# A change to a kernel

A Trainium2 kernel in Tile. Each change is traced through the code before it is run; then its result is given, and at the end why.

## The inputs

From the reference program:

~~~python
D_MODEL = 1024
BATCH = 1
SEQ = 128
DEPTH = 1
DEC_BATCH = 1
DEC_SEQ = 1024
PAST_LEN = 128
GRID_W = 64
N_ATT_HEADS = 8
DIFF_HEAD_DIM = 64
V_HEAD_DIM = 2 * DIFF_HEAD_DIM
QK_WIDTH = N_ATT_HEADS * 2 * DIFF_HEAD_DIM
D_ATT = N_ATT_HEADS * V_HEAD_DIM
D_LRU = 1024
N_LRU_BLOCKS = 8
LRU_BLOCK = D_LRU // N_LRU_BLOCKS
CONV_WIDTH = 4
LRU_C = 8.0
D_MIX = D_ATT + D_LRU
SPLITS = (QK_WIDTH, 2 * QK_WIDTH, 2 * QK_WIDTH + D_ATT, 2 * QK_WIDTH + 2 * D_ATT, 2 * QK_WIDTH + 2 * D_ATT + D_LRU)
D_IN_TOTAL = 2 * QK_WIDTH + 2 * D_ATT + 2 * D_LRU
ROPE_BASE = 10000.0
Q_BLOCK = 128
EPS = 1e-6
kernel_name = "hybrid_diffattn_rglru_prefix_step"
_drawn_inputs = setup_inputs
def setup_inputs(seed: int = 0) -> dict:
    key = jax.random.key(seed)
    ks = jax.random.split(key, 32)
    f32 = jnp.float32
    nrm = lambda k, s, sc: jax.random.normal(k, s, f32) * sc
    a0 = jax.random.uniform(ks[20], (DEPTH, 2, D_LRU), f32, 0.9, 0.999)
    s0 = a0 ** (1.0 / LRU_C)
    return {
        "x_prompt": nrm(ks[0], (BATCH, SEQ, D_MODEL), 1.0),
        "x_sample": nrm(ks[1], (DEC_BATCH, DEC_SEQ, D_MODEL), 1.0),
        "cache_k": nrm(ks[2], (DEC_BATCH, DEPTH, PAST_LEN, N_ATT_HEADS, 2 * DIFF_HEAD_DIM), 1.0),
        "cache_v": nrm(ks[3], (DEC_BATCH, DEPTH, PAST_LEN, N_ATT_HEADS, V_HEAD_DIM), 1.0),
        "state_lru": nrm(ks[4], (DEC_BATCH, DEPTH, 2, D_LRU), 0.5),
        "c": nrm(ks[5], (DEC_BATCH, D_MODEL), 1.0),
        "c_ctx": nrm(ks[6], (D_MODEL,), 1.0),
        "w_ada": nrm(ks[7], (DEPTH, D_MODEL, 3 * D_MODEL), 0.5 * D_MODEL ** -0.5),
        "b_ada": nrm(ks[8], (DEPTH, 3 * D_MODEL), 0.02),
        "g_pre": 1.0 + nrm(ks[9], (DEPTH, D_MODEL), 0.02),
        "w_in": nrm(ks[10], (DEPTH, D_MODEL, D_IN_TOTAL), D_MODEL ** -0.5),
        "lambda_q1": nrm(ks[11], (DEPTH, DIFF_HEAD_DIM), 0.1),
        "lambda_k1": nrm(ks[12], (DEPTH, DIFF_HEAD_DIM), 0.1),
        "lambda_q2": nrm(ks[13], (DEPTH, DIFF_HEAD_DIM), 0.1),
        "lambda_k2": nrm(ks[14], (DEPTH, DIFF_HEAD_DIM), 0.1),
        "g_subln": 1.0 + nrm(ks[15], (DEPTH, V_HEAD_DIM), 0.02),
        "conv_w": nrm(ks[16], (DEPTH, CONV_WIDTH, D_LRU), CONV_WIDTH ** -0.5),
        "conv_b": nrm(ks[17], (DEPTH, D_LRU), 0.02),
        "w_rgate": nrm(ks[18], (DEPTH, 2, N_LRU_BLOCKS, LRU_BLOCK, LRU_BLOCK), LRU_BLOCK ** -0.5),
        "b_rgate": nrm(ks[19], (DEPTH, 2, D_LRU), 0.02),
        "w_igate": nrm(ks[21], (DEPTH, 2, N_LRU_BLOCKS, LRU_BLOCK, LRU_BLOCK), LRU_BLOCK ** -0.5),
        "b_igate": nrm(ks[22], (DEPTH, 2, D_LRU), 0.02),
        "lru_lambda": jnp.log(s0) - jnp.log1p(-s0),
        "w_out": nrm(ks[23], (DEPTH, D_MIX, D_MODEL), D_MIX ** -0.5),
        "g_post": 1.0 + nrm(ks[24], (DEPTH, D_MODEL), 0.02),
    }
def setup_inputs(seed=0):
    import zlib
    import numpy as np
    out = dict(_drawn_inputs(seed))
    spreads = {}
    factors = {'cache_k': 8.0,
     'cache_v': 8.0,
     'state_lru': 3.653,
     'g_pre': 2.991,
     'lambda_q1': 3.533,
     'lambda_k1': 8.0,
     'lambda_q2': 8.0,
     'lambda_k2': 8.0,
     'g_subln': 26.343,
     'b_rgate': 8.0,
     'b_igate': 7.495,
     'g_post': 22.65}
    for name, (base, spread) in spreads.items():
        noise = np.random.default_rng([zlib.crc32(name.encode()), seed]).standard_normal(out[name].shape)
        drawn = base * np.exp(spread * noise) if base else spread * noise
        out[name] = __import__('jax').numpy.asarray(drawn.astype(out[name].dtype))
    for name, factor in factors.items():
        out[name] = (out[name] * factor).astype(out[name].dtype)
    return out
~~~

## The kernel

This version passes the check below. Parts that the changes do not touch are left out, as marked.

~~~python
from contextlib import ExitStack
import numpy as np
import concourse.bass as bass
import concourse.tile as tile
from concourse import mybir
from concourse._compat import with_exitstack
from concourse.masks import make_identity
F32 = mybir.dt.float32
F32R = mybir.dt.float32r
F16 = mybir.dt.float16
I32 = mybir.dt.int32
AF = mybir.ActivationFunctionType
ALU = mybir.AluOpType
AX = mybir.AxisListType
PSUM = bass.MemoryType.PSUM
DRAM = bass.MemoryType.DRAM
P = 128
D = 1024
KT = D // P
NH = 8
HD = 64
CTX = 128
LAT = 1024
T = CTX + LAT
# ... lines 25 to 31 stand in the diff
EPS = 1e-6
# ... lines 33 to 39 stand in the diff
    ("b_igate", 16), ("lru_lambda", 16), ("state_lru", 16), ("g_subln", 1), ("cond", 16),
]
VEC_OFF = {}
_o = 0
for _n, _w in VEC_LAYOUT:
    VEC_OFF[_n] = (_o, _o + _w)
    _o += _w
NVEC = _o
@with_exitstack
def hybrid_step_kernel(ctx: ExitStack, tc: tile.TileContext, io):
    nc = tc.nc
    V, S, G, PE = nc.vector, nc.scalar, nc.gpsimd, nc.tensor
    const = ctx.enter_context(tc.tile_pool(name="const", bufs=1))
    dr = ctx.enter_context(tc.tile_pool(name="dr", bufs=1, space=DRAM))
    def f(ap):
        return ap.bitcast(F32)
    def move(out, in_):
        nc.sync.dma_start(out=f(out), in_=f(in_))
    def split_lo(eng, lo, val, hi):
        eng.tensor_tensor(out=lo, in0=val, in1=f(hi), op=ALU.subtract)
    def mm3(out, lh, ll, rh, rl, start, stop):
        PE.matmul(out, lhsT=lh, rhs=rh, start=start, stop=False)
        PE.matmul(out, lhsT=lh, rhs=rl, start=False, stop=False)
        PE.matmul(out, lhsT=ll, rhs=rh, start=False, stop=stop)
    qs = [dr.tile([P, 3, T], F32R, name=f"qs{h}") for h in range(NH)]
    ks = [dr.tile([P, 2, T], F32R, name=f"ks{h}") for h in range(NH)]
    vs = [dr.tile([P, 9, 2 * P], F32, name=f"vs{i}") for i in range(NH // 2)]
    kcs = dr.tile([P, 2, NH, P], F32R, name="kcs")
    sgs = [dr.tile([P, T], F32, name=f"sgs{h}") for h in range(NH)]
    mix = [dr.tile([P, 2, T], F32R, name=f"mix{i}") for i in range(2 * KT)]
    gate_d = dr.tile([2, D], F32, name="gate_d")
    rst_d = [dr.tile([1, T], F32, name=f"rst{h}") for h in range(NH)]
    vec = const.tile([P, NVEC], F32, name="vec")
    nc.sync.dma_start(out=vec, in_=io["vecs"])
# ... lines 74 to 79 left out
    G.memset(onesf, 1.0)
    ones = const.tile([P, P], F32R, name="ones")
    V.tensor_copy(out=ones, in_=onesf)
    vmx = const.tile([P, NH, 10], F32, name="vmx")
    sgv = const.tile([P, NH], F32, name="sgv")
    epsh = const.tile([P, NH], F32, name="epsh")
    lamv = const.tile([P, 4, HD], F32, name="lamv")
    nc.sync.dma_start(out=lamv, in_=io["lamv"].to_broadcast([P, 4, HD]))
    lprod = const.tile([P, 2, HD], F32, name="lprod")
    V.tensor_tensor(out=lprod, in0=lamv[:, 0::2, :], in1=lamv[:, 1::2, :], op=ALU.mult)
    lsum = const.tile([P, 2], F32, name="lsum")
    V.tensor_reduce(out=lsum, in_=lprod, axis=AX.X, op=ALU.add)
    lexp = const.tile([P, 2], F32, name="lexp")
    S.activation(out=lexp, in_=lsum, func=AF.Exp)
    lam = const.tile([P, 1], F32, name="lam")
    V.tensor_tensor(out=lam, in0=lexp[:, 0:1], in1=lexp[:, 1:2], op=ALU.subtract)
    V.tensor_scalar(out=lam, in0=lam, scalar1=LAM_INIT, scalar2=None, op0=ALU.add)
    nsc = const.tile([P, 1], F32, name="nsc")
    V.tensor_scalar(out=nsc, in0=lam, scalar1=-1.0, scalar2=None, op0=ALU.mult)
    V.tensor_tensor(out=nsc, in0=nsc, in1=lam, op=ALU.max)
    V.tensor_scalar(out=nsc, in0=nsc, scalar1=1.0, scalar2=None, op0=ALU.max)
    V.reciprocal(out=nsc, in_=nsc)
    V.tensor_scalar(out=nsc, in0=nsc, scalar1=SC, scalar2=None, op0=ALU.mult)
    fac = const.tile([P, 2], F32, name="fac")
    V.tensor_copy(out=fac[:, 0:1], in_=nsc)
    V.scalar_tensor_tensor(out=fac[:, 1:2], in0=lam, scalar=-1.0, in1=nsc, op0=ALU.mult, op1=ALU.mult)
    epsk = const.tile([P, 1], F32, name="epsk")
    V.tensor_tensor(out=epsk, in0=nsc, in1=nsc, op=ALU.mult)
    V.tensor_scalar(out=epsk, in0=epsk, scalar1=EPS, scalar2=None, op0=ALU.mult)
    gsub = const.tile([P, 1], F32, name="gsub")
    V.tensor_scalar(out=gsub, in0=vcol("g_subln"), scalar1=1.0 - LAM_INIT, scalar2=None, op0=ALU.mult)
    epsc = const.tile([P, 1], F32, name="epsc")
    G.memset(epsc, EPS)
# ... lines 113 to 117 left out
    with ExitStack() as pa:
        psa = pa.enter_context(tc.tile_pool(name="psa", bufs=1, space=PSUM))
        def big(name):
            return psa.tile([P, 3, 512], F32, tag="big", name=name)
        def small(name):
            return psa.tile([P, 512], F32, tag="small", name=name, bufs=5)
        hp = pa.enter_context(tc.tile_pool(name="hp", bufs=1))
        hTh = [hp.tile([P, T], F32R, name=f"hTh{k}") for k in range(KT)]
        hTl = [hp.tile([P, T], F32R, name=f"hTl{k}") for k in range(KT)]
        wp = pa.enter_context(tc.tile_pool(name="wp", bufs=2))
        def load_w(pair):
            raw = wp.tile([P, 2, KT, P], F32, tag="wraw", name=f"wraw{pair}")
            nc.sync.dma_start(out=raw, in_=io["w_in"][2 * pair:2 * pair + 2].rearrange("m p k c -> p m k c"))
            hi = wp.tile([P, 2, KT, P], F32R, tag="whi", name=f"whi{pair}")
            lo = wp.tile([P, 2, KT, P], F32R, tag="wlo", name=f"wlo{pair}")
            for m in range(2):
                V.tensor_copy(out=hi[:, m], in_=raw[:, m])
                split_lo(G, lo[:, m], raw[:, m], hi[:, m])
            return hi, lo
        def inproj(w, m, name):
            hi, lo = w
            accs = []
            for j in range(NCH):
                acc = small(f"{name}_{j}")
                accs.append(acc[:, :CH])
                for k in range(KT):
                    mm3(acc[:, :CH], hi[:, m, k], lo[:, m, k],
                        hTh[k][:, j * CH:(j + 1) * CH], hTl[k][:, j * CH:(j + 1) * CH],
                        k == 0, k == KT - 1)
            return accs
        with ExitStack() as st:
            sp = st.enter_context(tc.tile_pool(name="sp", bufs=1))
            sw = st.enter_context(tc.tile_pool(name="sw", bufs=2))
            ca, cb = VEC_OFF["cond"]
            sig = sp.tile([P, KT, 2], F32, name="sig")
            S.activation(out=sig, in_=vec[:, ca:cb].rearrange("p (k w) -> p k w", w=2), func=AF.Sigmoid)
# ... lines 154 to 158 left out
            split_lo(V, csl, cs, csh)
            xt = [sp.tile([P, T], F32, name=f"xt{k}") for k in range(KT)]
            for k in range(KT):
                nc.sync.dma_start(out=xt[k], in_=io["xT"][:, k])
            ssq = big("ssq")
            for k in range(KT):
                sq = sw.tile([P, T], F32, tag="sq", name=f"sq{k}", bufs=1)
                S.activation(out=sq, in_=xt[k], func=AF.Square)
# ... lines 167 to 174 left out
            rt = sw.tile([P, T], F32, tag="sq", name="rt", bufs=1)
            S.activation(out=rt.rearrange("p (j c) -> p j c", j=NCH), in_=ssq[:, :, :CH], func=AF.Sqrt,
                         scale=1.0 / D, bias=epsc)
            rb = sp.tile([P, T], F32, name="rb")
            V.reciprocal(out=rb, in_=rt)
            nt = sw.tile([P, T], F32, tag="sq", name="nt", bufs=1)
# ... lines 181 to 188 left out
            def mod_block(col):
                acc = small(f"mod{col}")
# ... lines 191 to 266 left out
        with ExitStack() as lr:
            lp = lr.enter_context(tc.tile_pool(name="lp", bufs=1, reuse_waits="tile"))
# ... lines 269 to 275 left out
            for pr in range(NH // 2):
                wx = load_w(16 + pr)
                wg = load_w(20 + pr)
                for m in range(2):
                    n = 2 * pr + m
                    acc = inproj(wx, m, f"xacc{n}")
# ... lines 282 to 304 left out
                    for d in range(2):
                        for kind, bname in ((0, "b_rgate"), (2, "b_igate")):
# ... lines 307 to 312 left out
                            S.activation(out=gs.rearrange("p (j c) -> p j c", j=3), in_=ga[:, :, :UC], func=AF.Sigmoid,
                                         bias=vec[:, b0:b0 + 1])
                            gates[d, kind] = gs
                    aa, ww = [], []
                    for d in range(2):
                        sidx = 8 * d + n
                        a_ = lp.tile([P, UW], F32, tag="a", name=f"a{n}_{d}", bufs=2)
                        S.activation(out=a_, in_=gates[d, 0], func=AF.Exp, scale=spn[:, sidx:sidx + 1])
                        S.activation(out=gates[d, 0], in_=gates[d, 0], func=AF.Tanh, scale=spp[:, sidx:sidx + 1])
                        w_ = lp.tile([P, UW], F32, tag="w", name=f"w{n}_{d}", bufs=2)
                        V.tensor_tensor(out=w_, in0=a_, in1=a_, op=ALU.mult)
                        V.scalar_tensor_tensor(out=w_, in0=w_, scalar=1.0, in1=gates[d, 0], op0=ALU.add, op1=ALU.mult)
                        i_ = gates[d, 2]
                        G.tensor_tensor(out=i_, in0=i_, in1=u, op=ALU.mult)
                        aa.append(a_)
                        ww.append(w_)
                    for d in range(2):
                        S.activation(out=ww[d], in_=ww[d], func=AF.Sqrt)
                    for d in range(2):
# ... lines 332 to 336 left out
                        c0, c1 = 0, CTX
                        l0, l1 = ULAT, ULAT + LAT
                        step = 1 if d == 0 else -1
                        for b0, b1, init in ((c0, c1, 0.0), (l0, l1, st_)):
                            V.tensor_tensor_scan(out=h_[:, b0:b1][:, ::step], data0=a_[:, b0:b1][:, ::step],
                                                 data1=i_[:, b0:b1][:, ::step], initial=init, op0=ALU.mult, op1=ALU.add)
                        e0 = c1 - 1 if d == 0 else 0
                        V.tensor_copy(out=stout[:, sidx:sidx + 1], in_=h_[:, e0:e0 + 1])
                    hf, hb = ww
                    gacc = inproj(wg, m, f"gacc{n}")
                    sg = lp.tile([P, T], F32, tag="sg", name=f"lsg{n}")
                    for j in range(NCH):
                        c = slice(j * CH, (j + 1) * CH)
                        S.activation(out=sg[:, c], in_=gacc[j], func=AF.Sigmoid)
                        V.tensor_tensor(out=sg[:, c], in0=gacc[j], in1=sg[:, c], op=ALU.mult)
                    mh = lp.tile([P, T], F32R, tag="a", name=f"lmh{n}", bufs=2)
                    ml = lp.tile([P, T], F32R, tag="a", name=f"lml{n}", bufs=2)
                    for a, b, o in ((0, CTX, 0), (CTX, T, ULAT - CTX)):
                        V.tensor_tensor(out=hf[:, a + o:b + o], in0=hf[:, a + o:b + o], in1=hb[:, a + o:b + o], op=ALU.add)
                        V.tensor_tensor(out=sg[:, a:b], in0=sg[:, a:b], in1=hf[:, a + o:b + o], op=ALU.mult)
                    V.tensor_copy(out=mh, in_=sg)
                    split_lo(G, ml, sg, mh)
                    move(out=mix[KT + n][:, 0], in_=mh)
                    move(out=mix[KT + n][:, 1], in_=ml)
            nc.sync.dma_start(out=io["o_state"], in_=stout)
        with ExitStack() as qk:
            qp = qk.enter_context(tc.tile_pool(name="qp", bufs=2, reuse_waits="tile"))
            cosT = qp.tile([P, LAT], F32, name="cosT", bufs=1)
            sinT = qp.tile([P, LAT], F32, name="sinT", bufs=1)
            nc.sync.dma_start(out=cosT, in_=io["rope"][0])
            nc.sync.dma_start(out=sinT, in_=io["rope"][1])
            swap = [(i + 16) % 32 for i in range(32)]
            for pr in range(NH // 2):
                for which in range(2):
                    w = load_w(4 * which + pr)
                    for m in range(2):
                        h = 2 * pr + m
                        acc = inproj(w, m, f"qk{which}_{h}")
                        t_ = qp.tile([P, T], F32, tag="qf", name=f"qf{which}_{h}")
                        for j in range(NCH):
                            S.activation(out=t_[:, j * CH:(j + 1) * CH], in_=acc[j], func=AF.Copy,
                                         scale=1.0 if which else HD ** -0.5)
                        if which == 1:
                            tp = small(f"ktp{h}")
                            PE.transpose(tp[:, :P], t_[:, :CTX], ident)
                            ko = qp.tile([P, P], F32, tag="ko", name=f"ko{h}")
                            S.copy(out=ko, in_=tp[:, :P])
                            nc.sync.dma_start(out=io["o_k"][:, h * P:(h + 1) * P], in_=ko)
                        lat = t_[:, CTX:]
                        rs = qp.tile([P, LAT], F32, tag="rs", name=f"rs{which}_{h}", bufs=1)
# ... lines 387 to 389 left out
                        V.tensor_tensor(out=lat, in0=lat, in1=rs, op=ALU.add)
                        hi = qp.tile([P, T], F32R, tag="qhi", name=f"qhi{which}_{h}")
                        lo = qp.tile([P, T], F32R, tag="qlo", name=f"qlo{which}_{h}")
                        S.copy(out=hi, in_=t_)
                        split_lo(G, lo, t_, hi)
                        if which == 0:
                            for m2 in range(2):
                                for r in (slice(0, 64), slice(64, 128)):
                                    move(out=qs[h][r, m2], in_=hi[64 * m2:64 * m2 + 64])
                            move(out=qs[h][:, 2], in_=lo)
                        else:
                            move(out=ks[h][0:64, 0], in_=hi[0:64])
                            move(out=ks[h][64:128, 0], in_=lo[0:64])
                            move(out=ks[h][0:64, 1], in_=lo[64:128])
                            move(out=ks[h][64:128, 1], in_=hi[64:128])
                w = load_w(8 + pr)
                for t in range(T // P):
                    acc = small(f"v{pr}_{t}")
                    a3 = acc[:, :2 * P].rearrange("p (m c) -> p m c", m=2)
                    for k in range(KT):
                        mm3(a3, hTh[k][:, t * P:(t + 1) * P], hTl[k][:, t * P:(t + 1) * P],
                            w[0][:, :, k], w[1][:, :, k], k == 0, k == KT - 1)
                    vf = qp.tile([P, 2 * P], F32, tag="vf", name=f"vf{pr}_{t}", bufs=3)
                    S.copy(out=vf, in_=acc[:, :2 * P])
                    if t == 0:
                        nc.sync.dma_start(out=io["o_v"][:, 2 * pr * P:(2 * pr + 2) * P], in_=vf)
                    V.tensor_reduce(out=vmx[:, 2 * pr:2 * pr + 2, t], in_=vf.rearrange("p (m c) -> p m c", m=2), axis=AX.X,
                                    op=ALU.max, apply_absolute_value=True)
                    nc.sync.dma_start(out=vs[pr][:, t], in_=vf)
            vm = qp.tile([P, NH], F32, name="vm", bufs=1)
            V.tensor_reduce(out=vm, in_=vmx, axis=AX.X, op=ALU.max)
            tp = small("vmt")
            PE.transpose(tp[0:NH, :P], vm, ident)
            vr = qp.tile([NH, 1], F32, name="vr", bufs=1)
            V.tensor_reduce(out=vr, in_=tp[0:NH, :P], axis=AX.X, op=ALU.max)
            V.tensor_scalar(out=vr, in0=vr, scalar1=2.0 ** -100, scalar2=None, op0=ALU.max)
            V.tensor_scalar(out=vr.bitcast(I32), in0=vr.bitcast(I32), scalar1=0x7F800000, scalar2=None, op0=ALU.bitwise_and)
            V.reciprocal(out=vr, in_=vr)
            vb = qp.tile([NH, P], F32, name="vb", bufs=1)
            V.tensor_scalar(out=vb, in0=onesf[0:NH], scalar1=vr, scalar2=VSC, op0=ALU.mult, op1=ALU.mult)
            tp = small("vmt2")
            PE.transpose(tp[:, 0:NH], vb, ident[0:NH, 0:NH])
            V.tensor_copy(out=sgv, in_=tp[:, 0:NH])
            V.tensor_tensor(out=epsh, in0=sgv, in1=sgv, op=ALU.mult)
            V.tensor_scalar(out=epsh, in0=epsh, scalar1=epsk, scalar2=None, op0=ALU.mult)
        kp = ctx.enter_context(tc.tile_pool(name="kp", bufs=2, side="right", reuse_waits="tile"))
        with tc.tile_pool(name="gp", bufs=2, reuse_waits="tile") as gpool:
            for pr in range(NH // 2):
                w = load_w(12 + pr)
                for m in range(2):
                    h = 2 * pr + m
                    acc = inproj(w, m, f"ga_{h}")
                    sg = gpool.tile([P, T], F32, tag="sg", name=f"sg{h}")
                    for j in range(NCH):
                        c = slice(j * CH, (j + 1) * CH)
                        S.activation(out=sg[:, c], in_=acc[j], func=AF.Sigmoid)
# ... lines 446 to 598 stand in the diff
            dst = io["o_p"] if t == 0 else io["o_s"][(t - 1) * P:t * P]
            nc.sync.dma_start(out=xr, in_=src)
            o_ = acc_o[t]
            sq = tp_.tile([P, D], F32, tag="fsq", name=f"fsq{t}")
            ss = tp_.tile([P, 1], F32, tag="ss", name=f"ss{t}")
            S.activation(out=sq, in_=o_, func=AF.Square, accum_out=ss)
            rt = tp_.tile([P, 1], F32, tag="rt", name=f"frt{t}")
            S.activation(out=rt, in_=ss, func=AF.Sqrt, scale=1.0 / D, bias=epsc)
            r0 = tp_.tile([P, 1], F32, tag="r0", name=f"r0{t}")
            V.reciprocal(out=r0, in_=rt)
            V.tensor_scalar(out=ss, in0=ss, scalar1=1.0 / D, scalar2=EPS, op0=ALU.mult, op1=ALU.add)
            V.tensor_tensor(out=ss, in0=ss, in1=r0, op=ALU.mult)
            V.scalar_tensor_tensor(out=ss, in0=ss, scalar=-0.5, in1=r0, op0=ALU.mult, op1=ALU.mult)
            V.scalar_tensor_tensor(out=r0, in0=ss, scalar=1.5, in1=r0, op0=ALU.add, op1=ALU.mult)
# ... lines 613 to 620 stand in the diff
    inv = (np.float32(10000.0) ** (-np.arange(nf, dtype=np.float32) * np.float32(2.0) / np.float32(half))).astype(np.float32)
    t = np.arange(LAT)
    row = (t // GRID_W).astype(np.float32)
    col = (t % GRID_W).astype(np.float32)
    tab = np.zeros((2, P, LAT), np.float32)
    for p in range(P):
        d = p % HD
        pos = row if d < half else col
        ang = pos * inv[d % nf]
        tab[0, p] = np.cos(ang)
        tab[1, p] = np.sin(ang) * np.float32(-1.0 if (d % half) < nf else 1.0)
    return tab
_OUTS = [("o_p", (CTX, D)), ("o_s", (LAT, D)), ("o_k", (CTX, D)), ("o_v", (CTX, D)), ("o_state", (P, 16))]
def _layouts(inputs):
    a = {k: np.asarray(v) for k, v in inputs.items()}
    fm = lambda v, n: v.reshape(n, P).T
    cond = np.stack([a["c"].reshape(KT, P), a["c_ctx"].reshape(KT, P)], axis=1).reshape(2 * KT, P).T
    parts = {
        "b_ada": fm(a["b_ada"], 24), "g_pre": fm(a["g_pre"], 8), "conv_w": fm(a["conv_w"], 32),
        "conv_b": fm(a["conv_b"], 8), "b_rgate": fm(a["b_rgate"], 16), "b_igate": fm(a["b_igate"], 16),
        "lru_lambda": fm(a["lru_lambda"], 16), "state_lru": fm(a["state_lru"], 16),
        "g_subln": fm(a["g_subln"], 1), "cond": cond,
    }
    xp, xs = a["x_prompt"].reshape(CTX, D), a["x_sample"].reshape(LAT, D)
    xT = np.concatenate([xp, xs], axis=0).T.reshape(KT, P, T).transpose(1, 0, 2)
    out = {
        "vecs": np.concatenate([parts[n] for n, _ in VEC_LAYOUT], axis=1),
        "lamv": np.stack([a["lambda_q1"], a["lambda_k1"], a["lambda_q2"], a["lambda_k2"]], axis=1).reshape(1, 4, HD),
        "rope": _rope_tables(),
        "xT": xT,
        "x_prompt": xp,
        "x_sample": xs,
        "w_ada": a["w_ada"].reshape(D, 3 * D),
        "b_gate": a["b_ada"].reshape(1, 3 * D)[:, 2 * D:],
        "g_post": a["g_post"].reshape(1, D),
        "w_in": a["w_in"].reshape(KT, P, 48, P).transpose(2, 1, 0, 3),
        "cache_kT": a["cache_k"].reshape(CTX, NH, P).transpose(2, 1, 0),
        "cache_v": a["cache_v"].reshape(CTX, D),
        "w_rgate": a["w_rgate"].reshape(2, NH, P, P),
        "w_igate": a["w_igate"].reshape(2, NH, P, P),
        "w_out": a["w_out"].reshape(2 * D, D),
    }
    return {k: np.ascontiguousarray(v) for k, v in out.items()}
def kernel(**inputs):
# ... lines 665 to 669 left out
    arrays, io = {}, {}
    for name, arr in host.items():
        arrays[f"in_{name}_dram"] = arr
        io[name] = nc.dram_tensor(f"in_{name}_dram", arr.shape, mybir.dt.from_np(arr.dtype), kind="ExternalInput").ap()
    for name, shape in _OUTS:
        io[name] = nc.dram_tensor(f"out_{name}_dram", shape, F32, kind="ExternalOutput").ap()
    with _tile.TileContext(nc) as tc:
        hybrid_step_kernel(tc, io)
    r = _run(nc, [arrays], core_ids=[0]).results[0]
    got = {name: r[f"out_{name}_dram"] for name, _ in _OUTS}
    state = np.ascontiguousarray(got["o_state"].T.reshape(1, 1, 2, D))
    return (got["o_p"].reshape(1, CTX, D), got["o_s"].reshape(1, LAT, D),
            got["o_k"].reshape(1, 1, CTX, NH, P), got["o_v"].reshape(1, 1, CTX, NH, P), state)
~~~

## The check

Each version is built for the chip and then run in the instruction-level simulator with its race detector on. The run must end, and the outputs must be finite and agree with the reference within bounds. A version can fail by a data race, a semaphore race, a deadlock, NaN or inf, wrong values, a read of memory that it has not written, or a refusal by the build. The simulator fills memory that was never written with NaN and refuses most reads of bytes that still belong to an earlier tile. Tile gives a tile its slot at its first write; tiles of one tag take their slots in the order in which the code first writes them, while other ready work may be reordered; a deadlock over slots is found when the kernel is built.

## Change 1, to the kernel above

~~~diff
--- before.py
+++ after.py
@@ -25,7 +25,7 @@
 CH = 384
 NCH = T // CH
 KEYS = CTX + LAT
-NQ = LAT // P
+NT = T // P
 UW = 1158
 UC = UW // 3
 ULAT = 130
@@ -33,7 +33,6 @@
 SC = 4096.0
 LAM_INIT = 0.2
 GRID_W = 64
-HP = 480
 VSC = 2.0 ** 14
 VEC_LAYOUT = [
     ("b_ada", 24), ("g_pre", 8), ("conv_w", 32), ("conv_b", 8), ("b_rgate", 16),
@@ -446,153 +445,271 @@
                         V.tensor_tensor(out=sg[:, c], in0=acc[j], in1=sg[:, c], op=ALU.mult)
                     nc.sync.dma_start(out=sgs[h], in_=sg)
     with ExitStack() as pb:
-        psb_stack = ExitStack()
-        psb = psb_stack.enter_context(tc.tile_pool(name="psb", bufs=2, space=PSUM))
+        psb = pb.enter_context(tc.tile_pool(name="psb", bufs=2, space=PSUM))
+        op = pb.enter_context(tc.tile_pool(name="op", bufs=1, reuse_waits="tile"))
+        acc_o = [op.tile([P, D], F32, name=f"acc{t}") for t in range(NT)]
+        pb.enter_context(tc.manual_schedule())
         def big(name):
             return psb.tile([P, 3, 512], F32, tag="big", name=name)
-        def small(name, tag="pv"):
+        def small(name, tag):
             return psb.tile([P, 512], F32, tag=tag, name=name, bufs=1)
-        op = pb.enter_context(tc.tile_pool(name="op", bufs=1, reuse_waits="tile"))
-        acc_o = [op.tile([P, D], F32, name=f"acc{t}") for t in range(T // P)]
-        def out_group(first, kts, last):
-            wts = []
-            for kt in kts:
-                wr = op.tile([P, D], F32, tag="wor", name=f"wor{kt}", bufs=1)
-                nc.sync.dma_start(out=wr, in_=io["w_out"][kt * P:(kt + 1) * P])
-                wh = op.tile([P, D], F32R, tag="woh", name=f"woh{kt}", bufs=4)
-                wl = op.tile([P, D], F32R, tag="wol", name=f"wol{kt}", bufs=4)
-                S.copy(out=wh, in_=wr)
-                split_lo(G, wl, wr, wh)
-                wts.append((wh, wl))
-            for t in range(T // P):
-                lt = op.tile([P, 4, 2, P], F32R, tag="lt", name=f"lt{kts[0]}_{t}", bufs=2)
-                for i, kt in enumerate(kts):
-                    move(out=lt[:, i], in_=mix[kt][:, :, t * P:(t + 1) * P])
-                for half in range(2):
-                    po = small(f"po{kts[0]}_{t}_{half}", "po")
-                    for i in range(len(kts)):
-                        mm3(po, lt[:, i, 0], lt[:, i, 1], wts[i][0][:, half * 512:(half + 1) * 512],
-                            wts[i][1][:, half * 512:(half + 1) * 512], i == 0, i == len(kts) - 1)
-                    dst = acc_o[t][:, half * 512:(half + 1) * 512]
-                    if first:
-                        S.copy(out=dst, in_=po)
-                    else:
-                        V.tensor_tensor(out=dst, in0=dst, in1=po, op=ALU.add)
-                if last:
-                    finish(t)
+        wts = {}
+        def load_wo(kt):
+            wr = op.tile([P, D], F32, tag="wor", name=f"wor{kt}")
+            nc.sync.dma_start(out=wr, in_=io["w_out"][kt * P:(kt + 1) * P])
+            wh = op.tile([P, D], F32R, tag="woh", name=f"woh{kt}", bufs=4)
+            wl = op.tile([P, D], F32R, tag="wol", name=f"wol{kt}", bufs=4)
+            S.copy(out=wh, in_=wr)
+            split_lo(G, wl, wr, wh)
+            wts[kt] = (wh, wl)
+        lts = {}
+        def load_lt(g, t):
+            lt = op.tile([P, 4, 2, P], F32R, tag="lt", name=f"lt{g}_{t}", bufs=2)
+            for i in range(4):
+                move(out=lt[:, i], in_=mix[4 * g + i][:, :, t * P:(t + 1) * P])
+            lts[g, t] = lt
+        def out_mms(po, g, t, half):
+            lt = lts[g, t]
+            c = slice(half * 512, (half + 1) * 512)
+            for i in range(4):
+                wh, wl = wts[4 * g + i]
+                mm3(po, lt[:, i, 0], lt[:, i, 1], wh[:, c], wl[:, c], i == 0, i == 3)
+        def out_evac(po, first, t, half):
+            dst = acc_o[t][:, half * 512:(half + 1) * 512]
+            if first:
+                S.copy(out=dst, in_=po)
+            else:
+                V.tensor_tensor(out=dst, in0=dst, in1=po, op=ALU.add)
+        tiles = [(h, i) for h in range(NH) for i in range(NT)]
+        NTL = len(tiles)
+        kts, vts, qts, ots, st = {}, {}, {}, {}, {}
         with ExitStack() as at:
             kb = at.enter_context(tc.tile_pool(name="kb", bufs=1, reuse_waits="tile"))
-            for h in range(NH):
-                kt_ = kp.tile([P, 2, T + CTX], F32R, tag="kt", name=f"kt{h}")
-                move(out=kt_[:, :, 0:T], in_=ks[h])
-                move(out=kt_[:, :, T:], in_=kcs[:, :, h])
+            def load_k(h):
+                kts[h] = kp.tile([P, 2, T + CTX], F32R, tag="kt", name=f"kt{h}")
+                move(out=kts[h][:, :, 0:T], in_=ks[h])
+                move(out=kts[h][:, :, T:], in_=kcs[:, :, h])
+            def load_v(h):
                 vraw = kb.tile([P, 10, P], F32, tag="vraw", name=f"vraw{h}")
                 nc.sync.dma_start(out=vraw[:, 0:9], in_=vs[h // 2][:, :, (h % 2) * P:(h % 2 + 1) * P])
                 nc.sync.dma_start(out=vraw[:, 9], in_=io["cache_v"][:, h * P:(h + 1) * P])
-                vt = kb.tile([P, 2, 10, P], F16, tag="vt", name=f"vt{h}", bufs=2)
+                vts[h] = (vraw, kb.tile([P, 2, 10, P], F16, tag="vt", name=f"vt{h}", bufs=2))
+            def split_v(h):
+                vraw, vt = vts[h]
                 S.activation(out=vt[:, 0], in_=vraw, func=AF.Copy, scale=sgv[:, h:h + 1])
                 V.scalar_tensor_tensor(out=vt[:, 1], in0=vraw, scalar=sgv[:, h:h + 1], in1=vt[:, 0], op0=ALU.mult,
                                        op1=ALU.subtract)
-                ot = kb.tile([P, T], F32, tag="ot", name=f"ot{h}", bufs=2)
-                for grp in range(5):
-                    if grp == 0:
-                        qw, nq, key0, nk, q0 = CTX, 1, 0, CTX, 0
+            def geom(i):
+                if i == NT - 1:
+                    return 0, CTX, 0
+                return CTX, KEYS, CTX + i * P
+            def load_q(h, i):
+                w = P if i == NT - 1 else 2 * P
+                q0 = geom(i)[2]
+                qt = kp.tile([P, 3, 256], F32R, tag="qt", name=f"qt{h}_{i}")
+                move(out=qt[:, :, :w], in_=qs[h][:, :, q0:q0 + w])
+                for j in range(w // P):
+                    qts[h, i + j] = qt[:, :, j * P:(j + 1) * P]
+            def scores(n, mp):
+                h, i = tiles[n]
+                key0, nk, _ = geom(i)
+                if mp == 0:
+                    st[n] = {"mx": kb.tile([P, 2], F32, tag="mx", name=f"mx{n}", bufs=4),
+                             "sm": kb.tile([P, 2], F32, tag="sm", name=f"sm{n}", bufs=4)}
+                d = st[n]
+                w_ = min(CH, nk)
+                sps = big(f"s{n}_{mp}")
+                rows = slice(64 * mp, 64 * mp + 64)
+                qt, kt_ = qts[h, i], kts[h]
+                for j in range(nk // w_):
+                    c = slice(key0 + j * w_, key0 + (j + 1) * w_)
+                    PE.matmul(sps[:, j, :w_], lhsT=qt[:, mp], rhs=kt_[:, mp, c], start=True, stop=False)
+                    PE.matmul(sps[:, j, :w_], lhsT=qt[rows, 2], rhs=kt_[rows, mp, c], start=False, stop=True)
+                sv = sps[:, :nk // w_, :w_]
+                V.tensor_reduce(out=d["mx"][:, mp:mp + 1], in_=sv, axis=AX.XY, op=ALU.max, negate=True)
+                e_ = kp.tile([P, KEYS], F32, tag=f"e{mp}", name=f"e{n}_{mp}")
+                S.activation(out=e_[:, :nk].rearrange("p (j c) -> p j c", c=w_), in_=sv, func=AF.Exp,
+                             bias=d["mx"][:, mp:mp + 1], accum_out=d["sm"][:, mp:mp + 1])
+                d["e", mp] = e_[:, :nk]
+            def recip(n):
+                d = st[n]
+                d["rc"] = kb.tile([P, 2], F32, tag="rc", name=f"rc{n}", bufs=4)
+                V.reciprocal(out=d["rc"], in_=d["sm"])
+            def combine(n):
+                d = st[n]
+                h, i = tiles[n]
+                nk = geom(i)[1]
+                rc, e0, e1 = d["rc"], d["e", 0], d["e", 1]
+                V.tensor_tensor(out=rc, in0=rc, in1=fac, op=ALU.mult)
+                V.tensor_scalar(out=e0, in0=e0, scalar1=rc[:, 0:1], scalar2=None, op0=ALU.mult)
+                V.scalar_tensor_tensor(out=e1, in0=e1, scalar=rc[:, 1:2], in1=e0, op0=ALU.mult, op1=ALU.add)
+                a16 = kp.tile([P, 2, KEYS], F16, tag="a16", name=f"a16_{n}")
+                S.copy(out=a16[:, 0, :nk], in_=e1)
+                G.tensor_tensor(out=a16[:, 1, :nk], in0=e1, in1=a16[:, 0, :nk], op=ALU.subtract)
+                d["t16"] = kb.tile([P, 2, NT, P], F16, tag="t16", name=f"t16_{n}", bufs=4)
+                d["a16"] = a16
+            def transposes(n, part):
+                d = st[n]
+                nk = geom(tiles[n][1])[1]
+                nc.sync.dma_start_transpose(out=d["t16"][:, part, :nk // P], in_=d["a16"][:, part, :nk])
+            def pv(n):
+                h, i = tiles[n]
+                _, nk, q0 = geom(i)
+                if i == 0:
+                    ots[h] = kb.tile([P, T], F32, tag="ot", name=f"ot{h}", bufs=2)
+                vt, t16 = vts[h][1], st[n]["t16"]
+                acc = small(f"pv{n}", "pv")
+                for j in range(nk // P):
+                    vj = 0 if i == NT - 1 else j + 1
+                    mm3(acc[:, :P], vt[:, 0, vj], vt[:, 1, vj], t16[:, 0, j], t16[:, 1, j], j == 0, j == nk // P - 1)
+                S.copy(out=ots[h][:, q0:q0 + P], in_=acc[:, :P])
+                del st[n]
+            def head_end(h):
+                ot = ots[h]
+                d = {}
+                def squares():
+                    sq = kb.tile([P, T], F32, tag="x1", name=f"osq{h}")
+                    S.activation(out=sq, in_=ot, func=AF.Square)
+                    d["sqs"] = kb.tile([P, 2, T], F32R, tag="y1", name=f"osqs{h}")
+                    V.tensor_copy(out=d["sqs"][:, 0], in_=sq)
+                    split_lo(G, d["sqs"][:, 1], sq, d["sqs"][:, 0])
+                    d["row"] = kb.tile([1, T], F32, tag="x2", name=f"row{h}")
+                def sums(j):
+                    c = slice(j * CH, (j + 1) * CH)
+                    so = small(f"so{h}_{j}", "pv")
+                    for i in range(2):
+                        PE.matmul(so[0:2, :CH], lhsT=ones[:, 0:2], rhs=d["sqs"][:, i, c], start=i == 0, stop=i == 1)
+                    S.copy(out=d["row"][:, c], in_=so[0:1, :CH])
+                    if j == NCH - 1:
+                        d["xc"] = kb.tile([P, NT], F32, tag="xc", name=f"xc{h}")
+                        nc.sync.dma_start(out=d["xc"], in_=d["row"])
+                yi = kb.tile([P, NT], I32, tag="yi", name=f"yi{h}")
+                y_ = kb.tile([P, NT], F32, tag="y_", name=f"y_{h}")
+                tt = kb.tile([P, NT], F32, tag="tt", name=f"tt{h}")
+                def newton(k):
+                    xc = d["xc"]
+                    src = yi.bitcast(F32) if k < 7 else y_
+                    if k == 0:
+                        V.tensor_scalar(out=xc, in0=xc, scalar1=1.0 / P, scalar2=epsh[:, h:h + 1], op0=ALU.mult, op1=ALU.add)
+                    elif k == 1:
+                        V.tensor_scalar(out=yi, in0=xc.bitcast(I32), scalar1=1, scalar2=None, op0=ALU.logical_shift_right)
+                    elif k == 2:
+                        V.tensor_scalar(out=yi, in0=yi, scalar1=-1, scalar2=0x5F3759DF, op0=ALU.mult, op1=ALU.add)
+                    elif k == 3:
+                        V.tensor_scalar(out=xc, in0=xc, scalar1=-0.5, scalar2=None, op0=ALU.mult)
+                    elif k % 3 == 1:
+                        V.tensor_tensor(out=tt, in0=src, in1=src, op=ALU.mult)
+                    elif k % 3 == 2:
+                        V.tensor_tensor(out=tt, in0=tt, in1=xc, op=ALU.mult)
                     else:
-                        qw, nq, key0, nk, q0 = 256, 2, CTX, KEYS, CTX + (grp - 1) * 256
-                    nt_ = nk // P
-                    w_ = min(CH, nk)
-                    qt = kp.tile([P, 3, 256], F32R, tag="qt", name=f"qt{h}_{grp}")
-                    move(out=qt[:, :, :qw], in_=qs[h][:, :, q0:q0 + qw])
-                    t16 = kb.tile([P, 2, 2, 9, P], F16, tag="t16", name=f"t16{h}_{grp}", bufs=2)
-                    for qi in range(nq):
-                        nm = f"{h}_{grp}_{qi}"
-                        qc = slice(qi * P, (qi + 1) * P)
-                        mx = kb.tile([P, 2], F32, tag="mx", name=f"mx{nm}", bufs=4)
-                        sm = kb.tile([P, 2], F32, tag="sm", name=f"sm{nm}", bufs=4)
-                        es = []
-                        with tc.high_priority(offset=HP):
-                            for mp in range(2):
-                                sps = big(f"s{nm}_{mp}")
-                                rows = slice(64 * mp, 64 * mp + 64)
-                                for j in range(nk // w_):
-                                    c = slice(key0 + j * w_, key0 + (j + 1) * w_)
-                                    PE.matmul(sps[:, j, :w_], lhsT=qt[:, mp, qc], rhs=kt_[:, mp, c], start=True, stop=False)
-                                    PE.matmul(sps[:, j, :w_], lhsT=qt[rows, 2, qc], rhs=kt_[rows, mp, c],
-                                              start=False, stop=True)
-                                sv = sps[:, :nk // w_, :w_]
-                                V.tensor_reduce(out=mx[:, mp:mp + 1], in_=sv, axis=AX.XY, op=ALU.max, negate=True)
-                                e_ = kp.tile([P, KEYS], F32, tag=f"e{mp}", name=f"e{nm}_{mp}")
-                                S.activation(out=e_[:, :nk].rearrange("p (j c) -> p j c", c=w_), in_=sv, func=AF.Exp,
-                                             bias=mx[:, mp:mp + 1], accum_out=sm[:, mp:mp + 1])
-                                es.append(e_)
-                        rc = kb.tile([P, 2], F32, tag="rc", name=f"rc{nm}", bufs=4)
-                        V.reciprocal(out=rc, in_=sm)
-                        V.tensor_tensor(out=rc, in0=rc, in1=fac, op=ALU.mult)
-                        e0, e1 = es[0][:, :nk], es[1][:, :nk]
-                        V.tensor_scalar(out=e0, in0=e0, scalar1=rc[:, 0:1], scalar2=None, op0=ALU.mult)
-                        V.scalar_tensor_tensor(out=e1, in0=e1, scalar=rc[:, 1:2], in1=e0, op0=ALU.mult, op1=ALU.add)
-                        a16 = kp.tile([P, 2, KEYS], F16, tag="a16", name=f"a16{nm}")
-                        S.copy(out=a16[:, 0, :nk], in_=e1)
-                        G.tensor_tensor(out=a16[:, 1, :nk], in0=e1, in1=a16[:, 0, :nk], op=ALU.subtract)
-                        for i in range(2):
-                            nc.sync.dma_start_transpose(out=t16[:, qi, i, :nt_], in_=a16[:, i, :nk])
-                    pv = small(f"pv{h}_{grp}")
-                    pv3 = pv[:, :qw].rearrange("p (q c) -> p q c", c=P)
-                    for j in range(nt_):
-                        vj = j + 1 if grp else 0
-                        mm3(pv3, vt[:, 0, vj], vt[:, 1, vj], t16[:, :nq, 0, j], t16[:, :nq, 1, j], j == 0, j == nt_ - 1)
-                    S.copy(out=ot[:, q0:q0 + qw], in_=pv[:, :qw])
-                xc = kb.tile([P, 9], F32, tag="xc", name=f"xc{h}")
-                for j in range(NCH):
-                    c = slice(j * CH, (j + 1) * CH)
-                    sq = kb.tile([P, CH], F32, tag="osq", name=f"osq{h}_{j}", bufs=2)
-                    S.activation(out=sq, in_=ot[:, c], func=AF.Square)
-                    sqs = kb.tile([P, 2, CH], F32R, tag="osqs", name=f"osqs{h}_{j}")
-                    V.tensor_copy(out=sqs[:, 0], in_=sq)
-                    split_lo(G, sqs[:, 1], sq, sqs[:, 0])
-                    so = small(f"so{h}_{j}")
-                    for i in range(2):
-                        PE.matmul(so[0:2, :CH], lhsT=ones[:, 0:2], rhs=sqs[:, i], start=i == 0, stop=i == 1)
-                    row = kb.tile([1, CH], F32, tag="row", name=f"row{h}_{j}", bufs=2)
-                    S.copy(out=row, in_=so[0:1, :CH])
-                    nc.sync.dma_start(out=xc[:, 3 * j:3 * j + 3], in_=row)
-                V.tensor_scalar(out=xc, in0=xc, scalar1=1.0 / P, scalar2=epsh[:, h:h + 1], op0=ALU.mult, op1=ALU.add)
-                yi = kb.tile([P, 9], I32, tag="yi", name=f"yi{h}")
-                V.tensor_scalar(out=yi, in0=xc.bitcast(I32), scalar1=1, scalar2=None, op0=ALU.logical_shift_right)
-                V.tensor_scalar(out=yi, in0=yi, scalar1=-1, scalar2=0x5F3759DF, op0=ALU.mult, op1=ALU.add)
-                V.tensor_scalar(out=xc, in0=xc, scalar1=-0.5, scalar2=None, op0=ALU.mult)
-                y_ = kb.tile([P, 9], F32, tag="y_", name=f"y_{h}")
-                tt = kb.tile([P, 9], F32, tag="tt", name=f"tt{h}")
-                src = yi.bitcast(F32)
-                for _ in range(3):
-                    V.tensor_tensor(out=tt, in0=src, in1=src, op=ALU.mult)
-                    V.tensor_tensor(out=tt, in0=tt, in1=xc, op=ALU.mult)
-                    V.scalar_tensor_tensor(out=y_, in0=tt, scalar=1.5, in1=src, op0=ALU.add, op1=ALU.mult)
-                    src = y_
-                nc.sync.dma_start(out=rst_d[h].rearrange("o (j p i) -> (o p) j i", j=NCH, i=3),
-                                  in_=y_.rearrange("p (j i) -> p j i", i=3))
-                rb = kb.tile([P, T], F32, tag="rb", name=f"rb{h}")
-                nc.sync.dma_start(out=rb, in_=rst_d[h].to_broadcast([P, T]))
-                sg = kb.tile([P, T], F32, tag="sga", name=f"sga{h}")
-                nc.sync.dma_start(out=sg, in_=sgs[h])
-                for j in range(NCH):
-                    c = slice(j * CH, (j + 1) * CH)
-                    V.scalar_tensor_tensor(out=ot[:, c], in0=ot[:, c], scalar=gsub, in1=rb[:, c], op0=ALU.mult, op1=ALU.mult)
-                    G.tensor_tensor(out=ot[:, c], in0=ot[:, c], in1=sg[:, c], op=ALU.mult)
-                    mo = kb.tile([P, 2, CH], F32R, tag="mo", name=f"amo{h}_{j}", bufs=2)
-                    S.copy(out=mo[:, 0], in_=ot[:, c])
-                    split_lo(G, mo[:, 1], ot[:, c], mo[:, 0])
-                    move(out=mix[h][:, :, c], in_=mo)
-            out_group(True, [8, 9, 10, 11], False)
-            out_group(False, [12, 13, 14, 15], False)
-        psb_stack.close()
-        pst = pb.enter_context(tc.tile_pool(name="pst", bufs=6, space=PSUM, reuse_waits="tile"))
-        def small(name, tag):
-            return pst.tile([P, 512], F32, tag="t", name=name)
+                        V.scalar_tensor_tensor(out=y_, in0=tt, scalar=1.5, in1=src, op0=ALU.add, op1=ALU.mult)
+                def spread():
+                    nc.sync.dma_start(out=rst_d[h].rearrange("o (p j) -> (o p) j", j=NT), in_=y_)
+                    d["rb"] = kb.tile([P, T], F32, tag="x1", name=f"rb{h}")
+                    nc.sync.dma_start(out=d["rb"], in_=rst_d[h].to_broadcast([P, T]))
+                    d["sg"] = kb.tile([P, T], F32, tag="x2", name=f"sga{h}")
+                    nc.sync.dma_start(out=d["sg"], in_=sgs[h])
+                def scale():
+                    V.scalar_tensor_tensor(out=ot, in0=ot, scalar=gsub, in1=d["rb"], op0=ALU.mult, op1=ALU.mult)
+                    G.tensor_tensor(out=ot, in0=ot, in1=d["sg"], op=ALU.mult)
+                def store():
+                    mo = kb.tile([P, 2, T], F32R, tag="y1", name=f"amo{h}")
+                    S.copy(out=mo[:, 0], in_=ot)
+                    split_lo(G, mo[:, 1], ot, mo[:, 0])
+                    move(out=mix[h], in_=mo)
+                steps = [(0, squares), (1, lambda: sums(0)), (1, lambda: sums(1)), (2, lambda: sums(2))]
+                steps += [(4 + k // 6, (lambda k=k: newton(k))) for k in range(13)]
+                steps += [(6, spread), (7, scale), (8, store)]
+                return steps
+            units = [(g, t, half) for g in (2, 3, 0) for t in range(NT) for half in range(2)]
+            sched = {}
+            def at_period(n, fn):
+                sched.setdefault(n, []).append(fn)
+            start = {2: 3, 3: 27, 0: 58}
+            for g in (2, 3, 0):
+                for i in range(4):
+                    at_period(start[g] - 4 + i, (lambda kt=4 * g + i: load_wo(kt)))
+                for t in range(NT):
+                    at_period(start[g] - 2 + 2 * t, (lambda g=g, t=t: load_lt(g, t)))
+            unit_at = {}
+            for g in (2, 3, 0):
+                for u in range(18):
+                    unit_at[start[g] + u] = (g, u // 2, u % 2)
+            LAST = NTL + 3
+            rest = [unit_at.pop(p) for p in sorted(unit_at) if p >= NTL]
+            for n in range(-4, 0):
+                for fn in sched.get(n, []):
+                    fn()
+                if n == -4:
+                    load_k(0)
+                    load_q(0, 0)
+                    load_v(0)
+                if n == -1:
+                    split_v(0)
+            pending = None
+            n = 0
+            while n <= NTL + 12:
+                if n < NTL:
+                    h, i = tiles[n]
+                    if i % 2 == 0 and i < NT - 1:
+                        load_q(h, i + 2)
+                    elif i == NT - 1 and h + 1 < NH:
+                        load_q(h + 1, 0)
+                    if h + 1 < NH:
+                        if i == 1:
+                            load_k(h + 1)
+                        elif i == 2:
+                            load_v(h + 1)
+                        elif i == 6:
+                            split_v(h + 1)
+                    scores(n, 0)
+                if 0 <= n - 3 < NTL:
+                    pv(n - 3)
+                    if tiles[n - 3][1] == NT - 1:
+                        for delay, fn in head_end(tiles[n - 3][0]):
+                            at_period(n + 1 + delay, fn)
+                if 0 <= n - 1 < NTL:
+                    recip(n - 1)
+                if n < NTL:
+                    pass
+                if 0 <= n - 1 < NTL:
+                    combine(n - 1)
+                    transposes(n - 1, 0)
+                    transposes(n - 1, 1)
+                if n < NTL:
+                    scores(n, 1)
+                if pending:
+                    out_evac(*pending)
+                    pending = None
+                if n in unit_at:
+                    g, t, half = unit_at[n]
+                    po = small(f"po{g}_{t}_{half}", "po")
+                    out_mms(po, g, t, half)
+                    pending = (po, g == 2, t, half)
+                for fn in sched.get(n, []):
+                    fn()
+                n += 1
+            if pending:
+                out_evac(*pending)
         tp_ = pb.enter_context(tc.tile_pool(name="tail", bufs=2, reuse_waits="tile"))
         gb = [tp_.tile([P, D], F32, name=f"gb{w}", bufs=1) for w in range(2)]
         for w in range(2):
             nc.sync.dma_start(out=gb[w], in_=gate_d[w:w + 1].to_broadcast([P, D]))
+        for t in sorted({u[1] for u in rest}):
+            if (0, t) not in lts:
+                load_lt(0, t)
+        bank = {"i": 0, "tile": None}
+        def tail_unit(g, t, half):
+            if bank["i"] % 3 == 0:
+                bank["tile"] = big(f"tb{bank['i']}")
+            po = bank["tile"][:, bank["i"] % 3]
+            bank["i"] += 1
+            out_mms(po, g, t, half)
+            out_evac(po, False, t, half)
+        for u in rest:
+            tail_unit(*u)
+        for i in range(4):
+            load_wo(4 + i)
         def finish(t):
             xr = tp_.tile([P, D], F32, tag="xr", name=f"xr{t}", bufs=3)
             src = io["x_prompt"] if t == 0 else io["x_sample"][(t - 1) * P:t * P]
@@ -613,8 +730,13 @@
             V.scalar_tensor_tensor(out=o_, in0=o_, scalar=r0, in1=gb[1 if t == 0 else 0], op0=ALU.mult, op1=ALU.mult)
             V.tensor_tensor(out=xr, in0=xr, in1=o_, op=ALU.add)
             nc.scalar.dma_start(out=dst, in_=xr)
-        out_group(False, [0, 1, 2, 3], False)
-        out_group(False, [4, 5, 6, 7], True)
+        load_lt(1, 0)
+        for t in range(NT):
+            if t + 1 < NT:
+                load_lt(1, t + 1)
+            for half in range(2):
+                tail_unit(1, t, half)
+            finish(t)
 def _rope_tables():
     half = HD // 2
     nf = half // 2
~~~

### Trace

1. Hunks in order.
- Constants: `NQ` becomes `NT = T // P` = 9; `HP` goes.
- Pools: `psb` (bufs=2, PSUM) now lives for all of `pb`; `op` and `acc_o` follow; `tc.manual_schedule()` is entered; `pst` goes.
- Output projection: `out_group` becomes `load_wo`, `load_lt`, `out_mms`, `out_evac`; tags `wor`, `woh`, `wol`, `lt`, `po`.
- Attention: one 128-row tile per period, 72 tiles, prompt tile last in each head; tags `kt`, `qt`, `vraw`, `vt`, `e0`, `e1`, `a16`, `t16` (now bufs=4), `mx`, `sm`, `rc`, `ot`, `pv`.
- Head end: full-width tiles share tags `x1` (`osq`, `rb`), `x2` (`row`, `sga`), `y1` (`osqs`, `amo`); `xc` takes one DMA and `rst_d` gets a new layout.
- Driver: `sched`, `unit_at`, `rest`, and a loop up to n = NTL + 12 = 84.
- Tail: leftover units, then group 1, each in a bank of a `big` tile, with `finish(t)` at the end of each t.

2. PSUM. `big` is 3 banks x 2 = 6, `pv` is 1 and `po` is 1, so 8 of 8 banks. The tail adds no tag, because `tb` tiles use tag `big`. Each `bank["tile"][:, i % 3]` is [128, 512] fp32, exactly one bank, and `start=True` on its first matmul clears only that bank. Evacuation of one bank beside matmuls into the next touches separate banks. It fits.

3. SBUF. Old `kb`: 5120 + 10240 + 9216 + 18432 + 384 + 256 + 3072 + 3072 + 3072 + 4608 + 4608 + 6144 = 68224 bytes. New `kb`: vraw 5120, vt 10240, ot 9216, t16 4 x 4608 = 18432, small tiles 640, x1 4608, x2 4608, y1 9216, which is 62080. `op` and `kp` keep their tags and sizes. The tail pool needs about 8192 + 12288 + 8192 plus small tiles, under the space that `kb` frees. Space shrinks.

4. If the engines follow code order in the manual region, can a first write wait for a slot whose last reader comes later in the code? That can be a deadlock, if that reader is held behind the write, so each tag is run.
- `qt`, bufs=2: `load_q(0, 0)` at n=-4, `load_q(0, 2)` at n=0. At n=2 `load_q(0, 4)` needs the first slot, whose readers were periods 0 and 1. At i=6 `load_q(h, 8)` takes the slot of q4, read at 4 and 5. At i=8 `load_q(h + 1, 0)` takes that of q6, read at 6 and 7. At the next head's i=0, `load_q(h + 1, 2)` takes that of q8, read one period before.
- `kt`, bufs=2: head h+1 loads at i=1 of head h; head h-1's scores are all coded.
- `vraw`, bufs=1: loaded at i=2, and `split_v(h)` was coded at i=6 of head h-1.
- `vt`, bufs=2: first written by `split_v(h + 1)` at 9h+6; the last reader of vt(h-1) is pv of tile 9h-1 at period 9h+2.
- `e0`/`e1`: tile n needs n-2, read in `combine(n - 2)` during period n-1. `a16(n - 1)` needs a16(n-3), transposed in period n-2. `t16(n - 1)` needs t16(n-5), read by pv in period n-2. `mx`, `sm`, `rc` have four slots with shorter lives.

5. Head end, the tightest place. Head h-1's last pv is at period 9h+2; its steps sit at 9h+3+delay, so `squares` is at 9h+3, `spread` at 9h+9, `scale` at 9h+10, `store` at 9h+11. Does `ot{h+1}` collide, with bufs=2? Its first write is the `S.copy` in pv of tile 9h+9, at period 9h+12. `store` of head h-1 is at 9h+11, one period earlier. The next `squares` is also at 9h+12, so `x1`, `x2` and `y1` have seen `rb`, `sga` and `amo` fully coded. Within a head, `osq` is read in `squares`, `row` by the DMA in `sums(2)`, and `sqs` by `sums`, all before the second occupants. It closes with one period to spare.

6. Newton steps. Delays are 4 for k=0..5, 5 for k=6..11, 6 for k=12; `spread` follows k=12 in the list at delay 6. k=0 to 3 form x, the seed and -x/2. k=4 squares `yi`, k=5 multiplies by `xc`, k=6 writes `y_` with `src` still `yi` (k < 7), and k=7..12 make two rounds on `y_`. That is three rounds, as before. `lambda k=k` binds each k.

7. Layout. `dma_start(out=d["xc"], in_=d["row"])` pairs 1152 elements: xc[p, j] = row[9p + j]. The store to `"o (p j) -> (o p) j"` puts y[p, j] at 9p + j. The orders match, both tiles are fully covered, and the broadcast read of `rst_d[h]` follows the write in code on a tile that is tracked.

8. Scores and pv. For i=7, geom gives key0=128, nk=1152, q0=1024; three chunks of 384 end at 1280, the width of `kt`. For i=8: 0, 128, 0, one chunk. In pv, `vj` is j+1 = 1..9 for latent rows and 0 for the prompt; `t16[:, 0, j]` is written for j < nk/128 by `transposes`. `split_v(0)` runs at n=-1. `ot` columns 128..1151 come from i=0..7 and 0..127 from i=8, so `squares` reads only written bytes. `row` is filled by three sums before its DMA.

9. Output units. Group 2: `load_wo` at -1..2, lt(2,0) at 1, first unit at 3, last at 20. Group 3: weights 23..26, units 27..44. Group 0: weights 54..57, units 58..75. Four weight slots are free each time. For `lt`, t=2 is loaded at start+2, after units start and start+1. Is mix[3] ready at 56? Head 3's last pv is period 38 and its `store` 47. `first` is `g == 2`, and all 18 halves of `acc_o` get that copy before any add.

10. `rest` holds periods 72..75: (0,7,0), (0,7,1), (0,8,0), (0,8,1). lt(0,7) loads at 70 and lt(0,8) at 72, and the loop still drains `sched` there, so both are in `lts`. The unit of period 71 is evacuated at 72. Head 7's last pv is at 74 and `store` at 83, inside the limit of 84. Group 1's weights are coded after the last group 0 matmul; lt(1,0) takes lt(0,7)'s slot, and lt(1,t+1) the slot read at t-1.

11. DMA hazards. Two transposing streams in flight corrupt each other, per the Trainium skill's page on DMA; here every `dma_start_transpose` is on `nc.sync`, one stream. The PSUM collision rule (the PSUM page) concerns two engines in one bank and quadrant; `po`, `pv` and `big` are separate tiles on whole banks, and each `pv`/`so` occupant is copied out before the next starts.

12. Operands. `qt[rows, 2]` and `kt_[rows, mp, c]` start at the same partition, 0 or 64. GpSimd operands in `combine`, `scale` and `split_lo` are SBUF only. Both PSUM evacuators are Scalar or Vector with at most one PSUM input. A use of `NQ` or `HP` in omitted lines is not visible; the removed code held the printed use of `HP`.

13. Weighing. No fault was met. The riskiest new access is `ot{h+1}` and the shared `x1`/`y1` tags at 9h+12 against head h-1's `store`, closed by `steps += [(6, spread), (7, scale), (8, store)]`, which lands at 9h+11. What remains open is how `manual_schedule` treats pools opened inside it, which no printed line shows. The forecast is a pass.

Verdict before the run: it passes the check (chance of passing: 82 in 100).

### Result

The version passed the check.

## Why change 1 passed

A near version produced NaN or inf:

~~~text
NonfiniteError: mix3_92 has 32768 nan elements, 100%
~~~

From that version to this one:

~~~diff
--- before.py
+++ after.py
@@ -626,5 +626,5 @@
             def at_period(n, fn):
                 sched.setdefault(n, []).append(fn)
-            start = {2: 3, 3: 3 + 18 + 4, 0: 3 + 36 + 8}
+            start = {2: 3, 3: 27, 0: 58}
             for g in (2, 3, 0):
                 for i in range(4):
~~~

The easiest break is the read of `mix[3]` by group 0. Head h's last `pv` is in period 9h+11 and its `store` in 9h+20, so head 3 writes `mix[3]` in period 47. `load_lt(0, t)` sits at `start[0] - 2 + 2 * t`. With `start = {2: 3, 3: 27, 0: 58}` the first load is in period 56, nine later.

The near version had `3 + 36 + 8` = 47, which puts `load_lt(0, 0)` in 45. `load_lt(0, 1)` falls in 47, where it was entered into `sched` before head 3's `store` and so runs first. Both slices of `mix[3]` were read before any write in code order. The message fits: `mix3_92`, 32768 elements, is 128 x 2 x 128, one `lt` slice, all NaN. Heads 0 to 2 store in 20, 29 and 38, so only `mix[3]` was late.

The rule, from the code and the message: Tile orders a read after writes already traced, and memory never written holds NaN. A writer traced later gives the earlier read nothing to wait for. The change of group 3 from 25 to 27 does not bear on this, since `mix[12]` to `mix[15]` are written in the recurrence section. The pass is a simulator result; a chip was not run.

The trace in hindsight. The forecast was right. Step 9 decided it: "Head 3's last pv is period 38 and its `store` 47" against a load at 56, which is exactly the order that the near version broke. Steps 5 and 10 support it with the store at 9h+11 for head h-1 and at 83 for head 7.

Step 13 ranks the reuse of `ot`, `x1` and `y1` as riskiest, though the near run broke at the `mix[3]` read.

Step 12 left `NQ` and `HP` open over omitted lines, and step 13 left open how `manual_schedule` treats pools opened inside it. The passing build and run settle both for this version in the simulator.

To carry over. When a hand-written period schedule moves DRAM loads relative to the stores that feed them, compute the period and list position of the latest store and of the first load for every group, because a load traced before its store reads unwritten memory.
